# A change to a kernel

A Trainium2 kernel in raw Bass. Each change is traced through the code before it is run; then its result is given, and at the end why.

## The inputs

From the reference program:

~~~python
D_MODEL = 1024
BATCH = 1
SEQ = 256
DEPTH = 2
GRID_W = 64
CTX_LEN = 256
HEAD_DIM = 64
MIX_WIDTH = D_MODEL
RET_WIDTH = MIX_WIDTH // 4
SSD_WIDTH = MIX_WIDTH // 2
NA_WIDTH = MIX_WIDTH - RET_WIDTH - SSD_WIDTH
RET_HEADS = RET_WIDTH // HEAD_DIM
RET_DK = HEAD_DIM
SSD_HEADS = SSD_WIDTH // HEAD_DIM
SSD_HEADDIM = HEAD_DIM
SSD_GROUPS = 2
SSD_STATE = 64
SSD_CONV = 3
NA_HEADS = NA_WIDTH // HEAD_DIM
NA_WIN_ROWS = 8
NA_WIN_COLS = 16
NA_QBLOCK_COLS = 16
NA_KEY_COLS = NA_QBLOCK_COLS + NA_WIN_COLS
SCAN_CHUNK = 128
N_EXPERTS = 16
N_GROUPS = 4
EXPERTS_PER_GROUP = N_EXPERTS // N_GROUPS
TOP_K = 2
D_EXPERT = D_MODEL // 2
ROPE_BASE = 10000.0
EPS = 1e-6
IN_COLS = 4 * RET_WIDTH + 2 * SSD_WIDTH + 2 * SSD_GROUPS * SSD_STATE + 2 * SSD_HEADS + 3 * NA_WIDTH
SSD_XBC = SSD_WIDTH + 2 * SSD_GROUPS * SSD_STATE
SSD_XB = SSD_WIDTH + SSD_GROUPS * SSD_STATE
kernel_name = "hybrid_prefix_retention_ssd_natten_moe"
~~~

The reference program's inputs, by name, type and shape:

~~~text
x: float32 [1, 256, 1024]
c: float32 [1, 1024]
ctx: float32 [1, 256, 1024]
c_ctx: float32 [1024]
w_mod: float32 [2, 1024, 6144]
b_mod: float32 [2, 6144]
norm_mix: float32 [2, 1024]
norm_ffn: float32 [2, 1024]
w_in: float32 [2, 1024, 3088]
w_out: float32 [2, 1024, 1024]
ret_decay_f: float32 [2, 4]
ret_decay_b: float32 [2, 4]
ssd_conv_w: float32 [2, 3, 768]
ssd_conv_b: float32 [2, 768]
ssd_dt_bias_f: float32 [2, 8]
ssd_dt_bias_b: float32 [2, 8]
ssd_a_log_f: float32 [2, 8]
ssd_a_log_b: float32 [2, 8]
ssd_d: float32 [2, 8]
ssd_norm: float32 [2, 512]
na_q_norm: float32 [2, 64]
na_k_norm: float32 [2, 64]
na_rpb: float32 [2, 4, 15, 31]
router_w: float32 [1024, 16]
router_b: float32 [16]
w_gate: float32 [2, 16, 1024, 512]
w_up: float32 [2, 16, 1024, 512]
w_down: float32 [2, 16, 512, 1024]
~~~

## The kernel

This version passes the check below. Parts that the changes do not touch are left out, as marked.

~~~python
from contextlib import ExitStack
from dataclasses import dataclass
import math
import numpy as np
import concourse.bass as bass
from concourse import mybir
F32 = mybir.dt.float32
U32 = mybir.dt.uint32
I32 = mybir.dt.int32
ALU = mybir.AluOpType
ACT = mybir.ActivationFunctionType
AX = mybir.AxisListType
P = 128
D = 1024
KD = D // P
DEPTH = 2
GRID = 64
CTX = 256
SEQ = 256
TOK = CTX + SEQ
NT = TOK // P
HD = 64
RET_H, SSD_H, NA_H = 4, 8, 4
# ... lines 24 to 27 left out
EPS = 1e-6
# ... lines 29 to 38 left out
N_OUT = 2
SLOT = 4096
C_ID, C_LE, C_GT, C_GE, C_LT, C_ONE, C_DRET = (P * i for i in range(7))
# ... lines 42 to 52 left out
def shape_constants():
# ... lines 54 to 64 left out
    for n in range(2):
        t = np.arange(P) + n * P
        for axis, pos in enumerate((t // GRID, t % GRID)):
# ... lines 68 to 78 left out
def trunk(nc, ins, out):
    x, ctx_in = ins["x"], ins["ctx"]
    es = ExitStack()
    with es:
        sems = {}
        def S(name):
            if name not in sems:
                sems[name] = es.enter_context(nc.semaphore(name))
            return sems[name]
        def per_layer(name, l):
            T = len(tiles(l))
            jobs = in_jobs(l)
# ... lines 91 to 97 stand in the diff
                "vw_dve": 6, "st_pe": 6, "h_dve": 6, "mix_tr": KD, "mixT": KD,
                "diag0": len(segs(l)), "row0": len(segs(l)), "diag1": len(segs(l)), "row1": len(segs(l)),
                "ld_rowp": 16, "ld_bias": 16, "ld_nvw": 16, "nv_pe": NT, "nv_act": NT // 2,
            }
            table.update(dict.fromkeys(("sc_pe", "sl_dve", "mret_dve", "v_pool", "y_pe", "comb_dve", "dx_pool", "yz_dve",
                                        "yss_act", "gn_ms", "gn_rs", "na_out"), T))
            table.update(dict.fromkeys(("mf_dve", "mb_pool", "diag_pe"), 2 * T))
            table.update(dict.fromkeys(("s_pe", "mx_dve", "p_act", "pt_pe", "pt_dve", "pv_pe"), NA_H * T))
            table.update({"turn_pe": KD, "turn_act": KD, "f_stored": 16, "chosen_dve": 1, "pos_pe": 1, "rounds_dve": 1, "order_dve": 1})
# ... lines 107 to 113 stand in the diff
        def sb(name, *shape):
            return es.enter_context(nc.sbuf_tensor(name, [P, *shape], F32))
        h = sb("h", NT, D)
        featT = sb("featT", KD, TOK)
        tokA = sb("tokA", NT, D)
        ring = sb("ring", 2, SLOT)
        const = sb("const", N_CONST)
        colp = sb("colp", DEPTH, N_COLP)
        condT = sb("condT", KD, 2)
        silT = sb("silT", KD, 32)
        mod = sb("mod", DEPTH, 48, 2)
        modA = sb("modA", DEPTH, 2, KD, 2)
        rw = sb("rw", KD + 1, NE)
        rb = sb("rb", NE)
        stat = sb("stat", 24)
        stat2 = sb("stat2", 24)
# ... lines 130 to 132 left out
        rounds = es.enter_context(nc.sbuf_tensor("rounds", [P, 2 * DEPTH], I32))
# ... lines 134 to 170 left out
        xpad = carve(6, 2, CTX + 2)
# ... lines 172 to 187 left out
        diag = carve(2, D)
        grow = carve(2, D)
# ... lines 190 to 195 left out
        bias = carve(NA_H, 6, GRID)
# ... lines 197 to 255 left out
        ps = es.enter_context(nc.psum_tensor("ps", [P, 8, 512], F32))
        ident = const[:, C_ID:C_ID + P]
# ... lines 258 to 287 left out
        def tiles(l):
            return list(range(NT)) if l < DEPTH - 1 else [2, 3]
# ... lines 290 to 301 left out
        def cols_needed(l, piece, t):
            full = l < DEPTH - 1 or t >= 2
# ... lines 304 to 311 left out
        def segs(l):
            return [0, 1] if l < DEPTH - 1 else [1]
        def dve_jobs_done(l, name, i):
            jobs = in_jobs(l)
            n = next(n for n, q in enumerate(jobs) if q[0] == name and q[2] == i and q[3] == "D")
# ... lines 317 to 319 left out
        for l in range(DEPTH):
            STREAMS.append([(l, n) for n in range(N_FIRST, N_MOD)]
                           + [(l + 1, n) for n in range(N_FIRST) if l + 1 < DEPTH])
# ... lines 323 to 330 left out
        def mod_copy(l, u):
            if l > 0 and u < mods_in_scan(l):
                return tokA[:, u % 4, 768:768 + mod_width(l)]
            at = 512 * (u % 4)
            return featT.rearrange("p k c -> p (k c)")[:, at:at + mod_width(l)]
# ... lines 336 to 350 left out
        def static_pieces():
            p = []
            for l in range(DEPTH):
                if l == 0:
                    p += [("mod", *q) for q in STREAMS[0]]
                p += [("in", l, n) for n in range(N_IN)]
                p += [("mod", *q) for q in STREAMS[l + 1]]
                p += [("out", l, n) for n in range(N_OUT)]
# ... lines 359 to 362 left out
        def stream_of(piece):
            return next(n for n, q in enumerate(STREAMS) if piece[1:] in q)
# ... lines 365 to 367 left out
        def use_of(piece):
            kind, l, n = piece
            if kind == "mod":
                st = stream_of(piece)
                return "mod_pe", st, (STREAMS[st].index((l, n)) + 1) * 512 // mod_width(st)
            if kind == "in":
                return "in_pe", l, 1 + max(i for i, j in enumerate(in_jobs(l)) if j[0] == IN_PIECES[n][0])
            return "out_pe", l, N_OUT * (len(tiles(l)) - 1) + n + 1
        def before(piece):
            ps_ = static_pieces()
            same = [q for q in ps_[:ps_.index(piece)] if slot_of(q) == slot_of(piece)]
# ... lines 379 to 384 stand in the diff
            T = len(tiles(l))
            return (first * (2 * NT // 4) + n_round * (2 * T // 4) + (q // 4 + 1)) * 16
        def ended(l, first, n_round, n):
# ... lines 388 to 391 left out
        class Plan:
# ... lines 393 to 411 left out
            def unit_of(self, q):
                return next(u for u, qs in enumerate(self.units()) if q in qs)
# ... lines 414 to 425 left out
        PLANS = [Plan(*TIERS[l], ORDERS[l], (NE - 2, NE - 1) if l == DEPTH - 1 else ()) for l in range(DEPTH)]
        assert all(p.small(NE - 1) for p in PLANS)
        for q in PLANS[DEPTH - 1].joined:
            assert PLANS[DEPTH - 1].small(q) and PLANS[DEPTH - 1].ranks[q] == q
# ... lines 430 to 459 left out
        rows_in = [nc.dram_tensor(f"ffn_rows{l}", (P * len(tiles(l)), D), F32, kind="Internal").ap() for l in range(DEPTH)]
        rows_out = [nc.dram_tensor(f"expert_rows{l}", (PLANS[l].no_row() + 1, D), F32, kind="Internal").ap() for l in range(DEPTH)]
        block = es.enter_context(nc.Block())
        @block.sync
        def _(sp):
# ... lines 465 to 481 left out
            def layer_rows(l):
                rp = ins["rowp"]
                sp.dma_start(rowp, bass.AP(rp.tensor, l * N_ROWP, [[0, P], [1, N_ROWP]])).then_inc(S("ld_rowp"), 16)
                sp.dma_start(bias.rearrange("p a b c -> p (a b c)"), ins["bias"][l]).then_inc(S("ld_bias"), 16)
# ... lines 486 to 561 left out
            sp.wait_ge(S("no_row"), 16 * DEPTH)
            for t in range(2):
                sp.wait_ge(S("h_end"), summed(DEPTH - 1, first, R, 1 - t))
# ... lines 565 to 567 left out
        def _(pe):
            mm = nc.tensor.matmul
            tr = nc.tensor.transpose
# ... lines 571 to 580 left out
            def mod_unit(l, u):
                n, c = divmod(u * mod_width(l), 512)
                q = ("mod", *STREAMS[l][n])
# ... lines 584 to 599 left out
            def modulation(l):
                pe.wait_ge(S("sil"), 1)
                for u in range(mod_units(l)):
                    mod_unit(l, u)
# ... lines 604 to 624 stand in the diff
                        w = IN_PIECES[p][2]
                        W = piece(("in", l, p), w)
                    if n == 0 or jobs[n - 1][0] != name and kind != "fold":
# ... lines 628 to 632 left out
                            pe.wait_ge(S("in_dve"), upto("in_dve", l, d))
                    bank = ps[:, n % 4, :]
                    if kind == "f":
# ... lines 636 to 641 stand in the diff
                        for k in range(KD):
                            g = 32 * (k % 4)
                            o = mm(bank[g:g + 32, :], W[:, k, 240:272], featT[:, k, :], start=k < 4, stop=k >= 4)
# ... lines 645 to 648 left out
                    else:
                        lo, hi = cols_needed(l, name, i)
                        for k in range(KD):
                            o = mm(bank[:, lo:hi], featT[:, k, P * i:P * i + P], W[:, k, lo:hi],
# ... lines 653 to 660 left out
            def turn_scan_operands(l):
                pe.wait_ge(S("in_dve"), upto("in_dve", l, dve_jobs_done(l, "ret_qk", NT - 1)))
                for n, f in enumerate((4, 0, 1, 2, 3)):
# ... lines 664 to 667 left out
                    for t in range(NT):
                        i = tr(ps[:, 4 + n % 2, P * t:P * t + P], src[:, P * t:P * t + P], ident)
                    i.then_inc(S("x_tr"), 1)
                for t in range(NT):
# ... lines 672 to 675 left out
                    for b in range(0 if full else 2, 4):
                        i = tr(ps[:, 6 + t % 2, P * b:P * b + P], qk[:, t, P * b:P * b + P], ident)
                    i.then_inc(S("ret_tr"), 1)
            def turn_na_operands(l):
# ... lines 680 to 682 left out
                for t in range(NT):
# ... lines 684 to 687 left out
                    for b in range(0 if full else 2, 4):
                        i = tr(ps[:, 6 + t % 2, P * b:P * b + P], nqk[:, t, P * b:P * b + P], ident)
                    i.then_inc(S("naT_tr"), 1)
            def decay_sums(l):
# ... lines 692 to 694 left out
                for n, (tri, a) in enumerate(((LE, f), (GE, b), (GT, f), (LT, b))):
                    mm(ps[:, 4, 48 * n:48 * n + 48], tri, a, start=True, stop=True)
                mm(ps[:, 4, 192:288], ONE, Aall[:, :, :], start=True, stop=True).then_inc(S("cum_pe"), 1)
            def states(l):
                pe.wait_ge(S("x_evac"), upto("x_evac", l, 5))
                pe.wait_ge(S("ret_evac"), upto("ret_evac", l, NT))
                for n, (d, t) in enumerate(STATE_STEPS):
# ... lines 702 to 774 left out
            def scan(l):
# ... lines 776 to 782 left out
                for n, t in enumerate(tiles(l)):
                    scan_tile(l, n, t)
            def na_values(l, ts):
                pe.wait_ge(S("ld_nvw"), upto("ld_nvw", l, 16))
                for t in ts:
                    for k in range(KD):
                        i = mm(ps[:, 6 + t // 2, 256 * (t % 2):256 * (t % 2) + 256], featT[:, k, P * t:P * t + P], nvw[:, k, :],
                               start=k == 0, stop=k == KD - 1)
                    i.then_inc(S("nv_pe"), 1)
            def attention(l):
                un = att_units(l)
                pe.wait_ge(S("comb_dve"), upto("comb_dve", l, len(tiles(l))))
                def scores(n):
                    t, hd = un[n]
                    s = slice(64 * (hd % 2), 64 * (hd % 2) + 64)
                    keys = TOK if t >= 2 else CTX
# ... lines 799 to 803 left out
                    if lat:
                        j = 2 - 2 * (t - 2)
                        pe.wait_ge(S("ld_bias"), upto("ld_bias", l, 16))
                        i = mm(ps[:, n % 2, CTX:TOK], ident, bias[:, hd, j:j + 4, :], start=False, stop=True)
                    i.then_inc(S("s_pe"), 1)
                def turn(n):
# ... lines 810 to 814 left out
                    for b in range(nk):
                        i = tr(ps[:, 2 + n % 2, P * b:P * b + P], Pm[:, n % 2, P * b:P * b + P], ident)
# ... lines 817 to 844 left out
            def output(l):
                ts = tiles(l)
                pe.wait_ge(S("na_out"), upto("na_out", l, len(ts)))
                for k in range(KD):
                    if k >= 2:
                        pe.wait_ge(S("mixT"), upto("mixT", l, k - 1))
                    for t in ts:
                        i = tr(ps[:, 6 + k % 2, P * t:P * t + P], tokA[:, t, P * k:P * k + P], ident)
# ... lines 853 to 855 left out
                pe.wait_ge(S("mod_evac"), upto("mod_evac", l + 1, 1))
                n = 0
                for half in range(N_OUT):
# ... lines 859 to 864 stand in the diff
                            pe.wait_ge(S("res_dve"), upto("res_dve", l, n - 1))
                        for k in range(KD):
                            i = mm(ps[:, 4 + n % 2, :], featT[:, k, P * t:P * t + P], piece(p)[:, k, :],
# ... lines 868 to 877 stand in the diff
                               start=True, stop=True)
# ... lines 879 to 886 stand in the diff
                for k in range(KD):
                    g = 32 * (k % 4)
                    i = mm(ps[g:g + 32, 0, P * ts[0]:TOK], rw[:, k:k + 2, :], featT[:, k, P * ts[0]:TOK],
# ... lines 890 to 896 left out
            def turn_back(l):
                for k in range(KD):
# ... lines 899 to 902 left out
                    for t in tiles(l):
                        i = tr(ps[:, 4 + k % 4, P * t:P * t + P], featT[:, k, P * t:P * t + P], ident)
# ... lines 905 to 911 left out
            def experts(l):
# ... lines 913 to 922 left out
                def turn_x(r, u):
# ... lines 924 to 926 left out
                    for k in range(KD):
                        o = tr(ps[:, 5 + k // 4, P * (k % 4):P * (k % 4) + P], gathered[u % 2][:, P * k:P * k + P], ident)
# ... lines 929 to 955 left out
                def turn_h(r, q):
# ... lines 957 to 959 left out
                    for b in range(plan.columns(q) // P):
                        o = tr(ps[:, 2, P * b:P * b + P], hp[:, P * b:P * b + P], ident)
# ... lines 962 to 986 left out
                def turn_slots(r):
                    pe.wait_ge(S("row_steps"), r.all * 23 + (n_round * 4 + 26))
                    pe.wait_ge(S("who_dve"), r.heads + (len(units) + 1))
                    for j in range(2):
                        for i in range(T):
                            c = P * (T * j + i)
                            o = tr(ps[:, 7, c:c + P], slot_gate[:, j, i, :], ident)
                    o.then_inc(S("join_pe"), 1)
                def join(r, q):
# ... lines 996 to 998 left out
                    for i in range(T):
                        for half in range(2):
                            s = slice(64 * half, 64 * half + 64)
# ... lines 1002 to 1005 left out
                pe.wait_ge(S("row1"), upto("row1", l, len(segs(l))))
# ... lines 1007 to 1011 left out
                with pe.Fori(0, R) as n_round:
# ... lines 1013 to 1031 left out
                        if plan.joined and q == NE - 4:
                            turn_slots(r)
                    down(r, NE - 1)
                    for q in plan.joined:
# ... lines 1036 to 1049 stand in the diff
                experts(l)
        @block.scalar
        def _(act):
            A = nc.scalar.activation
# ... lines 1054 to 1062 left out
            def mod_rows(l, units):
                for u in units:
                    act.wait_ge(S("mod_pe"), upto("mod_pe", l, u + 1))
                    A(mod_copy(l, u), mod_row(l, u), ACT.Identity).then_inc(S("mod_row"), 1)
            def square_rows(l, which, ts):
                for t in ts:
# ... lines 1069 to 1082 stand in the diff
                    i.then_inc(S(which + "_evac"), 1)
            def project(l):
                jobs = in_jobs(l)
                act.wait_ge(S("pad_zero"), upto("pad_zero", l, 1))
                for n, (name, kind, i, eng) in enumerate(jobs):
# ... lines 1088 to 1099 left out
                    if kind == "f":
                        if l < DEPTH - 1 or i != 5:
                            A(xpad[:, i, :, 1:CTX + 1], heads(bank, 2), ACT.Identity).then_inc(S("in_act"), 1)
                        else:
                            A(xpad[:, i, 1, 1:CTX + 1], bank[:, CTX:TOK], ACT.Identity).then_inc(S("in_act"), 1)
                    elif kind == "dt":
                        A(dtT, bank, ACT.Identity).then_inc(S("in_act"), 1)
                    elif name == "ret_vg":
                        o = A(ret(XV[:, i, :], HD).rearrange("p g (j c) -> p j g c", j=2),
                              bank[:, 0:256].rearrange("p (j g c) -> p j g c", j=2, g=2), ACT.Identity)
                        if i in tiles(l):
                            o = A(tokA[:, i, 0:256], bank[:, 256:512], ACT.Silu)
                        o.then_inc(S("in_act"), 1)
                    else:
                        A(tokA[:, i, 256:768], bank, ACT.Silu).then_inc(S("in_act"), 1)
                    if (name, i) == ("z", tiles(l)[len(tiles(l)) // 2 - 1]):
                        turn_na_operands(l)
            def convolved(l):
                for n, f in enumerate((4, 5, 0, 1, 2, 3)):
                    act.wait_ge(S("conv_dve"), upto("conv_dve", l, n + 1))
                    dst = xT[:, f, :] if f < 4 else BCT[:, f - 4, :]
                    if f == 5 and l == DEPTH - 1:
                        dst = dst[:, CTX:TOK]
# ... lines 1123 to 1130 left out
            def turn_scan_operands(l):
                for n, f in enumerate((4, 0, 1, 2, 3)):
# ... lines 1133 to 1136 left out
                    A(dst, src, ACT.Identity).then_inc(S("x_evac"), 1)
                for t in range(NT):
                    lo = 0 if t in tiles(l) else 2
                    act.wait_ge(S("ret_tr"), upto("ret_tr", l, t + 1))
                    A(retT[:, lo:4, P * t:P * t + P], heads(ps[:, 6 + t % 2, :], 4)[:, lo:4, :],
                      ACT.Identity).then_inc(S("ret_evac"), 1)
            def turn_na_operands(l):
                for t in range(NT):
                    lo = 0 if t in tiles(l) else 2
                    act.wait_ge(S("naT_tr"), upto("naT_tr", l, t + 1))
                    A(naT[:, lo:4, P * t:P * t + P], heads(ps[:, 6 + t % 2, :], 4)[:, lo:4, :],
                      ACT.Identity).then_inc(S("naT_evac"), 1)
            def softplus(l):
# ... lines 1150 to 1152 left out
                link(A(dta[:, :, :], dta[:, :, :], ACT.Exp, scale=-1.0))
                A(dta[:, :, :], dta[:, :, :], ACT.Ln, bias=1.0).then_inc(S("dt_ln"), 1)
            def scan(l):
# ... lines 1156 to 1169 left out
                for n in range(len(ts)):
# ... lines 1171 to 1173 left out
                    A(heads(sq, 2), ssd(line(y2), HD), ACT.Square,
                      accum_out=stat[:, 8 + n:9 + n]).then_inc(S("yss_act"), 1)
# ... lines 1176 to 1178 left out
            def na_values(l):
                for b in range(NT // 2):
                    act.wait_ge(S("nv_pe"), upto("nv_pe", l, 2 * b + 2))
                    A(nav[:, 2 * b:2 * b + 2, :], heads(ps[:, 6 + b, :], 2), ACT.Identity).then_inc(S("nv_act"), 1)
            def attention(l):
                for n, (t, hd) in enumerate(att_units(l)):
                    keys = TOK if t >= 2 else CTX
# ... lines 1186 to 1188 left out
                    A(Pm[:, n % 2, 0:keys], ps[:, n % 2, 0:keys], ACT.Exp, bias=nmx[:, n:n + 1],
                      accum_out=nsum[:, n:n + 1]).then_inc(S("p_act"), 1)
                    mod_rows(l + 1, mod_at(l + 1, "unit", n))
            def mixT(l):
                ts = tiles(l)
                lo, hi = P * ts[0], P * ts[-1] + P
                for k in range(KD):
                    act.wait_ge(S("mix_tr"), upto("mix_tr", l, k + 1))
                    A(featT[:, k, lo:hi], ps[:, 6 + k % 2, lo:hi], ACT.Identity).then_inc(S("mixT"), 1)
            def gate_rows(l, which):
                act.wait_ge(S(f"row{which}_pe"), upto(f"row{which}_pe", l, 1))
                for seg in segs(l):
                    A(grow[:, seg, :], flat(2 * seg, 1024), ACT.Identity).then_inc(S(f"row{which}"), 1)
            def affinities(l):
# ... lines 1203 to 1205 left out
                A(affT[:, P * ts[0]:TOK], ps[:, 0, P * ts[0]:TOK], ACT.Identity).then_inc(S("rt_act"), 1)
            def sigmoids(l):
                ts = tiles(l)
                act.wait_ge(S("rt_tr"), upto("rt_tr", l, 1))
# ... lines 1210 to 1216 stand in the diff
                    A(tokA[:, ts[0]:NT, P * k:P * k + P], heads(ps[:, 4 + k % 4, :], NT)[:, ts[0]:NT, :],
                      ACT.Identity).then_inc(S("turn_act"), 1)
                act.wait_ge(S("turn_act"), upto("turn_act", l, KD))
                act.dma_start(rows_in[l].rearrange("(t p) d -> p t d", p=P), tokA[:, ts[0]:NT, :]
                              ).then_inc(S("f_stored"), 16)
            def experts(l):
# ... lines 1223 to 1228 left out
                def turned_x(r, u):
# ... lines 1230 to 1232 left out
                    A(XT[:, u % 2, :, :], heads(flat(5, 1024), KD), ACT.Identity).then_inc(S("xT_act"), 1)
# ... lines 1234 to 1239 left out
                def turned_h(r, q):
# ... lines 1241 to 1245 left out
                    A(H_[:, 0:n, :], heads(ps[:, 2, 0:P * n], n), ACT.Identity).then_inc(S("hT_act"), 1)
# ... lines 1247 to 1259 left out
                with act.Fori(0, R) as n_round:
# ... lines 1261 to 1263 left out
                    for q in range(NE):
# ... lines 1265 to 1274 left out
                        if plan.joined and q == NE - 4:
                            act.wait_ge(S("join_pe"), n_round * 3 + 1)
                            A(slot_rows.rearrange("p j t s -> p (j t s)"), ps[:, 7, :], ACT.Identity).then_inc(S("slots_act"), 1)
                    if not plan.joined:
                        store(r, NE - 1)
                    for i in range(0 if plan.joined else T):
                        t = t0 + i
                        act.wait_ge(S(f"back{2 * i % 4}"), backs(l, 2 * i, first, n_round))
                        A(tokA[:, t, :], back[2 * i % 4], ACT.Identity, scale=gate2[:, 1, t:t + 1]).then_inc(S("half_act"), 1)
            for l in range(DEPTH):
                if l == 0:
                    act.wait_ge(S("ld_h"), 32)
                square_rows(l, "a", range(NT))
# ... lines 1288 to 1290 left out
                project(l)
                scan(l)
                na_values(l)
# ... lines 1294 to 1300 stand in the diff
                turn_back(l)
                experts(l)
        @block.vector
        def _(dve):
# ... lines 1305 to 1313 left out
            def modulation(l):
                dve.wait_ge(S("ld_colp"), 16 * DEPTH)
                dve.wait_ge(S("mod_turned"), upto("mod_turned", l, 1))
                parts = []
                for m in sorted({m for m, _ in STREAMS[l]}):
                    mine = [n for n, q in enumerate(STREAMS[l]) if q[0] == m]
# ... lines 1320 to 1322 left out
                for m, lo, hi, at in parts:
                    i = V.tensor_tensor(mod[:, m, lo:hi, :], cols[:, at:at + hi - lo, :],
                                        spread(colp[:, m, L_BMOD + lo:L_BMOD + hi], 2), ALU.add)
                after(i, "mod_evac", l, 1)
                for m, lo, hi, at in parts:
                    for which, c in ((0, L_NMIX), (1, L_NFFN)):
                        b = 24 * which + 8
                        if lo <= b < hi:
                            i = V.scalar_tensor_tensor(modA[:, m, which, :, :], mod[:, m, b:b + 8, :], 1.0,
                                                       spread(colp[:, m, c:c + 8], 2), ALU.add, ALU.mult)
                i.then_inc(S("modA"), 1)
            def norm_rows(l, which, ts):
                n = len(ts)
                for m, group in enumerate(norm_groups(ts)):
                    a = slice(group[0], group[-1] + 1)
                    dve.wait_ge(S(which + "_sq"), upto(which + "_sq", l, n if m else n - 1))
                    V.tensor_scalar(stat2[:, a], stat[:, a], 1.0 / D, EPS, ALU.mult, ALU.add
                                    ).then_inc(S(which + "_ms"), 1)
                for m, group in enumerate(norm_groups(ts)):
                    dve.wait_ge(S(which + "_rs"), upto(which + "_rs", l, m + 1))
                    for t in group:
                        V.tensor_scalar(tokA[:, t, :], h[:, t, :], stat2[:, t:t + 1], None, ALU.mult
                                        ).then_inc(S(which + "_hn"), 1)
# ... lines 1346 to 1354 stand in the diff
                    i.then_inc(S(which + "_evac_dve"), 1)
            def project(l):
                jobs = in_jobs(l)
                for n, (name, kind, i, eng) in enumerate(jobs):
                    if eng != "D":
# ... lines 1360 to 1379 left out
            def convolve(l):
                for n, f in enumerate((4, 5, 0, 1, 2, 3)):
                    dve.wait_ge(S("in_act"), upto("in_act", l, n + 1 + (n >= 2)))
                    full = l < DEPTH - 1 or f != 5
                    dst = heads(xT[:, f, :] if f < 4 else BCT[:, f - 4, :], 2)
                    sg = slice(0, 2) if full else slice(1, 2)
                    w = [colp[:, l, L_CW + 3 * f + j:L_CW + 3 * f + j + 1] for j in range(3)]
                    src = [xpad[:, f, sg, j:j + CTX] for j in range(3)]
# ... lines 1388 to 1392 left out
            def na_squares(l):
# ... lines 1394 to 1400 left out
                V.tensor_scalar(rs[:, :, 4:8], rs[:, :, 4:8], 1.0 / HD, EPS, ALU.mult, ALU.add)
                V.tensor_scalar(rs[:, ts[0]:NT, 0:4], rs[:, ts[0]:NT, 0:4], 1.0, HD * EPS, ALU.mult, ALU.add
# ... lines 1403 to 1503 left out
            def scan_tail(l, n):
# ... lines 1505 to 1508 left out
                V.tensor_tensor(y2s, ys, heads(tokA[:, t, 256:768], 2), ALU.mult).then_inc(S("yz_dve"), 1)
# ... lines 1510 to 1517 left out
                V.tensor_scalar(var, var, 1.0 / HD, EPS, ALU.mult, ALU.add)
                dve.wait_ge(S("yss_act"), upto("yss_act", l, n + 1))
                V.tensor_scalar(stat2[:, 20:21], stat[:, 8 + n:9 + n], 1.0 / (SSD_H * HD), EPS, ALU.mult, ALU.add
                                ).then_inc(S("gn_ms"), 1)
            def scan_gate(l, n):
# ... lines 1523 to 1526 left out
                var = heads(stat2[:, 16:20], 2)
                dve.wait_ge(S("gn_rs"), upto("gn_rs", l, n + 1))
                V.scalar_tensor_tensor(heads(tokA[:, t, 256:768], 2), y2s, stat2[:, 20:21],
                                       heads(rowp[:, R_NORM:R_NORM + 512], 2), ALU.mult, ALU.mult)
                link(V.tensor_tensor(yr, yr, spread2(var, HD), ALU.mult))
                g = tokA[:, t, 0:256].rearrange("p (j g c) -> p g j c", j=2, g=2)
# ... lines 1533 to 1544 left out
            def attention(l):
                un = att_units(l)
                def maximum(n):
                    keys = TOK if un[n][0] >= 2 else CTX
# ... lines 1549 to 1558 left out
                def normalise(tile):
                    t = tiles(l)[tile]
                    c = slice(NA_H * tile, NA_H * tile + NA_H)
                    dve.wait_ge(S("pv_pe"), upto("pv_pe", l, NA_H * (tile + 1)))
                    link(V.reciprocal(nrec[:, c], nsum[:, c]))
                    o = V.tensor_tensor(heads(tokA[:, t, 768:1024], NA_H), heads(ps[:, 4 + 2 * (tile % 2), 0:256], NA_H),
# ... lines 1565 to 1575 left out
            def gate_diag(l, which):
                for seg in segs(l):
                    c = 24 * which + 16
                    V.tensor_tensor(heads(diag[:, seg, :], KD), repeat(ident, KD),
                                    spread(mod[:, l, c:c + 8, seg], P), ALU.mult).then_inc(S(f"diag{which}"), 1)
            def residual(l):
                dve.wait_ge(S("row0"), upto("row0", l, len(segs(l))))
# ... lines 1583 to 1585 left out
                for t in ts:
                    for half in range(N_OUT):
                        c = slice(512 * half, 512 * half + 512)
                        dve.wait_ge(S("out_pe"), upto("out_pe", l, n + 1))
# ... lines 1590 to 1595 stand in the diff
                t0 = ts[0]
                dve.wait_ge(S("ld_rb"), 16)
                V.memset(key[:, 0:1], 2.0 ** 20)
                V.memset(key[:, 1:2], 2.0 ** 19)
# ... lines 1600 to 1665 left out
            def assign(l):
# ... lines 1667 to 1700 left out
                V.tensor_scalar(rounds[:, DEPTH + l:DEPTH + l + 1], few[:, 1:2], -1.0, None, ALU.add).then_inc(S("rounds_dve"), 1)
# ... lines 1702 to 1709 left out
            def experts(l):
# ... lines 1711 to 1804 left out
                def add_rows(n_round):
                    for i in range(T):
# ... lines 1807 to 1809 left out
                        V.scalar_tensor_tensor(tokA[:, t, :], back[q % 4], gate2[:, 0, t:t + 1], tokA[:, t, :], ALU.mult, ALU.add
                                               ).then_inc(S("both_dve"), 1)
                        dve.wait_ge(S("both_dve"), ended(l, first, n_round, i + 1))
                        V.tensor_tensor(tokA[:, t, :], tokA[:, t, :], grow[:, t // 2, :], ALU.mult).then_inc(S("gated_dve"), 1)
                        dve.wait_ge(S("gated_dve"), ended(l, first, n_round, i + 1))
                        V.tensor_tensor(h[:, t, :], h[:, t, :], tokA[:, t, :], ALU.add).then_inc(S("h_end"), 1)
                dve.wait_ge(S("row1"), upto("row1", l, len(segs(l))))
# ... lines 1817 to 1854 left out
            for l in range(DEPTH):
                norm_rows(l, "a", range(NT))
# ... lines 1857 to 1860 left out
                na_scale(l)
                scan(l)
                attention(l)
# ... lines 1864 to 1870 stand in the diff
                experts(l)
        @block.gpsimd
        def _(pool):
# ... lines 1874 to 1881 left out
            def rope(l):
                for n, t in enumerate((2, 3)):
# ... lines 1884 to 1890 left out
                    for half in range(2):
                        o, s = slice(16 * half, 16 * half + 16), slice(16 - 16 * half, 32 - 16 * half)
# ... lines 1893 to 1933 left out
            def scan_tail(l, n):
                pool.wait_ge(S("gn_ms"), upto("gn_ms", l, n + 1))
                rsqrt(stat2[:, 16:21], 5).then_inc(S("gn_rs"), 1)
# ... lines 1937 to 1984 left out
            for l in range(DEPTH):
# ... lines 1986 to 1989 left out
                for c in (0, CTX + 1):
                    i = G.memset(xpad[:, :, :, c:c + 1], 0.0)
                i.then_inc(S("pad_zero"), 1)
                for m, group in enumerate(norm_groups(range(NT))):
                    pool.wait_ge(S("a_ms"), upto("a_ms", l, m + 1))
                    rsqrt(stat2[:, group[0]:group[-1] + 1], len(group)).then_inc(S("a_rs"), 1)
# ... lines 1996 to 2005 left out
                for n in range(len(ts)):
                    skip_part(l, n)
                    if n + 1 < len(ts):
# ... lines 2009 to 2015 stand in the diff
_RAW = ["x", "ctx", "router_w", "router_b"]
def _lines(w):
    return np.ascontiguousarray(np.swapaxes(w.reshape(*w.shape[:-2], -1, P, w.shape[-1]), -3, -2)
                                ).reshape(*w.shape[:-2], P, -1)
def _bias(rpb):
# ... lines 2021 to 2024 left out
    out = np.zeros((DEPTH, 2, GRID, NA_H, 6, GRID), np.float32)
# ... lines 2026 to 2028 left out
    return out.reshape(DEPTH, P, -1)
def _layout(i):
# ... lines 2031 to 2035 left out
    for k, n in (("w_mod", N_MOD), ("w_out", N_OUT)):
        w = np.asarray(i[k])
        a[k] = _lines(np.swapaxes(w.reshape(DEPTH, D, n, 512), 1, 2))
    w_in = np.asarray(i["w_in"])
    for n, (_, c, w) in enumerate(IN_PIECES):
        a[f"w_in{n}"] = _lines(w_in[:, :, c:c + w])
    a["bias"] = _bias(np.asarray(i["na_rpb"]))
# ... lines 2043 to 2047 left out
    cw = cw.reshape(DEPTH, 3, 6, P).transpose(0, 3, 2, 1).reshape(DEPTH, P, 18)
# ... lines 2049 to 2052 left out
    qn = np.broadcast_to(g("na_q_norm")[:, None], (DEPTH, NA_H, HD)).reshape(DEPTH, -1)
    kn = np.broadcast_to(g("na_k_norm")[:, None], (DEPTH, NA_H, HD)).reshape(DEPTH, -1)
# ... lines 2055 to 2060 left out
def kernel(**inputs):
# ... lines 2062 to 2067 left out
    out = nc.dram_tensor("out_0", (SEQ, D), F32, kind="ExternalOutput").ap()
    trunk(nc, ins, out)
    r = _run(nc, [arrays], core_ids=[0])
    return r.results[0]["out_0"].reshape(1, SEQ, D)
~~~

## The check

Each version is built for the chip and then run in the instruction-level simulator with its race detector on. The run must end, and the outputs must be finite and agree with the reference within bounds. A version can fail by a data race, a semaphore race, a deadlock, NaN or inf, wrong values, a read of memory that it has not written, or a refusal by the build. The simulator fills memory that was never written with NaN and refuses most reads of bytes that still belong to an earlier tile.

## Change 1, to the kernel above

~~~diff
--- before.py
+++ after.py
@@ -91,7 +91,7 @@
             a, d = emptied(jobs, len(jobs))
             table = {
                 "mod_pe": mod_units(l), "mod_row": mod_units(l), "in_pe": len(jobs), "in_act": a, "in_dve": d, "out_pe": N_OUT * T, "res_dve": N_OUT * T,
-                "a_sq": NT, "a_hn": NT, "a_tr": KD, "a_evac": KD // 2, "a_evac_dve": KD // 2, "f_sq": T, "f_hn": T, "f_tr": KD, "f_evac": KD // 2, "f_evac_dve": KD // 2,
+                "a_sq": NT, "a_hn": NT, "a_tr": KD if l == 0 else 2 * KD, "a_evac": KD // 2, "a_evac_dve": KD // 2, "f_sq": T, "f_hn": T, "f_tr": KD + f_turned(l), "f_evac": (KD + f_turned(l)) // 2, "f_evac_dve": (KD + f_turned(l)) // 2, "f_ms": len(f_groups(l)), "f_rs": len(f_groups(l)),
                 "conv_dve": 6, "conv_act": 6, "x_tr": 5, "x_evac": 5, "ret_tr": NT, "ret_evac": NT, "rope": 2,
                 "na_sq": NT, "na_ss": NT, "na_norm": NT, "naT_tr": NT, "naT_evac": NT,
                 "rf_dve": T + 1, "rb_pool": T + 1, "seg_pe": T + 1, "e_act": T + 1,
@@ -107,7 +107,7 @@
             table.update(dict.fromkeys(("mod_turned", "mod_evac", "modA", "pad_zero", "na_ms", "na_rs",
                                         "dt_abs", "dt_ln", "nA_act", "loga", "cum_pe", "ex_act", "row0_pe",
                                         "row1_pe", "rt_pe", "rt_act", "rt_tr", "rt_sig"), 1))
-            table.update(dict.fromkeys(("a_ms", "a_rs", "f_ms", "f_rs"), 2))
+            table.update(dict.fromkeys(("a_ms", "a_rs"), 2))
             return table[name]
         def upto(name, l, n):
             return n + sum(per_layer(name, m) for m in range(l))
@@ -379,6 +379,10 @@
             return same[-1] if same else None
         def joined_sum(i):
             return flat(5 * i, 1024)
+        def f_groups(l):
+            return [[0, 1], [2], [3]] if l < DEPTH - 1 else [[2], [3]]
+        def f_turned(l):
+            return KD if l < DEPTH - 1 else 0
         def norm_groups(ts):
             return [list(ts)[:-1], list(ts)[-1:]]
         def backs(l, q, first, n_round):
@@ -604,21 +608,27 @@
                     if u == 1:
                         norm_transpose(l, "a", range(NT), range(4))
                 mod_end(l)
+            def tiles_turned(l):
+                for t in range(NT):
+                    pe.wait_ge(S("a_hn"), upto("a_hn", l, t + 1))
+                    for k in range(KD):
+                        i = tr(ps[:, k, P * t:P * t + P], tokA[:, t, P * k:P * k + P], ident)
+                        if t % 2 == 1:
+                            i.then_inc(S("a_tr"), 1)
             def norm_transpose(l, which, ts, blocks=range(KD)):
-                pe.wait_ge(S(which + "_hn"), upto(which + "_hn", l, len(ts)))
+                pe.wait_ge(S(which + "_hn"), upto(which + "_hn", l, len(ts) if which == "a" else len(tiles(l))))
                 if which == "f":
                     pe.wait_ge(S("row1"), upto("row1", l, len(segs(l))))
                 for k in blocks:
                     if k >= 4:
                         name = which + ("_evac" if k % 2 == 0 else "_evac_dve")
-                        pe.wait_ge(S(name), upto(name, l, (k - 4) // 2 + 1))
+                        ahead = f_turned(l) // 2 if which == "f" else 0
+                        pe.wait_ge(S(name), upto(name, l, ahead + (k - 4) // 2 + 1))
                     for j, t in enumerate(ts):
                         i = tr(ps[:, 1 + k % 4, P * t:P * t + P], tokA[:, t, P * k:P * k + P], ident)
                     i.then_inc(S(which + "_tr"), 1)
             def project(l):
                 jobs = in_jobs(l)
-                pe.wait_ge(S("a_evac"), upto("a_evac", l, KD // 2))
-                pe.wait_ge(S("a_evac_dve"), upto("a_evac_dve", l, KD // 2))
                 for n, (name, kind, i, _) in enumerate(jobs):
                     if kind != "fold":
                         p = [q[0] for q in IN_PIECES].index(name)
@@ -636,6 +646,9 @@
                         c = P * (i % 4)
                         lo = 0 if (l < DEPTH - 1 or i != 5) else CTX
                         for k in range(KD):
+                            if n == 0:
+                                evac = "a_evac" if k % 2 == 0 else "a_evac_dve"
+                                pe.wait_ge(S(evac), upto(evac, l, k // 2 + 1))
                             o = mm(bank[:, lo:TOK], W[:, k, c:c + P], featT[:, k, lo:TOK],
                                    start=k == 0, stop=k == KD - 1)
                     elif kind == "dt":
@@ -859,6 +872,8 @@
                     p = ("out", l, half)
                     pe.wait_ge(S(f"piece{slot_of(p)}"), landed(p))
                 for t in ts:
+                    if f_turned(l) and t == ts[-1]:
+                        context_turned(l)
                     for half in range(N_OUT):
                         p = ("out", l, half)
                         if n >= 2:
@@ -868,10 +883,21 @@
                                    start=k == 0, stop=k == KD - 1)
                         i.then_inc(S("out_pe"), 1)
                         n += 1
+            def context_turned(l):
+                pe.wait_ge(S("row0"), upto("row0", l, len(segs(l))))
+                pe.wait_ge(S("f_hn"), upto("f_hn", l, 2))
+                for k in range(KD):
+                    for t in range(2):
+                        c = 256 * (k % 2) + P * t
+                        i = tr(ps[:, k // 2, c:c + P], tokA[:, t, P * k:P * k + P], ident)
+                    i.then_inc(S("f_tr"), 1)
             def gate_rows(l, which):
                 pe.wait_ge(S(f"diag{which}"), upto(f"diag{which}", l, len(segs(l))))
                 if which == 1:
                     pe.wait_ge(S("row0"), upto("row0", l, len(segs(l))))
+                    if f_turned(l):
+                        pe.wait_ge(S("f_evac"), upto("f_evac", l, f_turned(l) // 2))
+                        pe.wait_ge(S("f_evac_dve"), upto("f_evac_dve", l, f_turned(l) // 2))
                 for seg in segs(l):
                     for hf in range(2):
                         i = mm(ps[:, 2 * seg + hf, :], ONE, diag[:, seg, 512 * hf:512 * hf + 512],
@@ -879,8 +905,8 @@
                 i.then_inc(S(f"row{which}_pe"), 1)
             def router(l):
                 ts = tiles(l)
-                pe.wait_ge(S("f_evac"), upto("f_evac", l, KD // 2))
-                pe.wait_ge(S("f_evac_dve"), upto("f_evac_dve", l, KD // 2))
+                pe.wait_ge(S("f_evac"), upto("f_evac", l, (KD + f_turned(l)) // 2))
+                pe.wait_ge(S("f_evac_dve"), upto("f_evac_dve", l, (KD + f_turned(l)) // 2))
                 pe.wait_ge(S("ld_rw"), 16)
                 pe.wait_ge(S("zeroed"), 2)
                 pe.wait_ge(S("row1"), upto("row1", l, len(segs(l))))
@@ -1036,14 +1062,17 @@
                         join(r, q)
             modulation(0)
             for l in range(DEPTH):
-                norm_transpose(l, "a", range(NT), range(4 if l == 0 else 0, KD))
+                if l == 0:
+                    norm_transpose(l, "a", range(NT), range(4, KD))
+                else:
+                    tiles_turned(l)
                 project(l)
                 scan(l)
                 na_values(l, range(NT - 1))
                 attention(l)
                 output(l)
                 gate_rows(l, 1)
-                norm_transpose(l, "f", tiles(l))
+                norm_transpose(l, "f", [2, 3])
                 router(l)
                 turn_back(l)
                 places(l)
@@ -1069,14 +1098,30 @@
                     if which == "a" and l > 0:
                         act.wait_ge(S("h_end"), summed(l - 1, *rounds_run[l - 1], NT - 1 - t))
                     elif which == "f":
-                        act.wait_ge(S("res_dve"), upto("res_dve", l, N_OUT * (t - ts[0] + 1)))
+                        act.wait_ge(S("res_dve"), upto("res_dve", l, N_OUT * (t - tiles(l)[0] + 1)))
                     A(tokA[:, t, :], h[:, t, :], ACT.Square, accum_out=stat[:, t:t + 1]).then_inc(S(which + "_sq"), 1)
+            def context_evac(l):
+                act.wait_ge(S("modA"), upto("modA", l + 1, 1))
+                for k in range(0, KD, 2):
+                    act.wait_ge(S("f_tr"), upto("f_tr", l, k + 1))
+                    A(featT[:, k, 0:CTX], ps[:, k // 2, 256 * (k % 2):256 * (k % 2) + CTX], ACT.Identity,
+                      scale=modA[:, l, 1, k, 0:1], bias=mod[:, l, 24 + k, 0:1]).then_inc(S("f_evac"), 1)
             def norm_evac(l, which, ts):
                 m = 0 if which == "a" else 1
                 act.wait_ge(S("modA"), upto("modA", l + m, 1))
+                if which == "a" and l > 0:
+                    for seg in range(2):
+                        for k in range(0, KD, 2):
+                            act.wait_ge(S("a_tr"), upto("a_tr", l, KD * seg + k + 1))
+                            c = slice(CTX * seg, CTX * seg + CTX)
+                            i = A(featT[:, k, c], ps[:, k, c], ACT.Identity,
+                                  scale=modA[:, l, m, k, seg:seg + 1], bias=mod[:, l, 24 * m + k, seg:seg + 1])
+                            if seg == 1:
+                                i.then_inc(S("a_evac"), 1)
+                    return
                 for k in range(0, KD, 2):
-                    act.wait_ge(S(which + "_tr"), upto(which + "_tr", l, k + 1))
-                    for seg in (segs(l) if which == 'f' else [0, 1]):
+                    act.wait_ge(S(which + "_tr"), upto(which + "_tr", l, (f_turned(l) if which == "f" else 0) + k + 1))
+                    for seg in ([1] if which == "f" else [0, 1]):
                         c = slice(CTX * seg, CTX * seg + CTX)
                         i = A(featT[:, k, c], ps[:, 1 + k % 4, c], ACT.Identity,
                               scale=modA[:, l, m, k, seg:seg + 1], bias=mod[:, l, 24 * m + k, seg:seg + 1])
@@ -1210,7 +1255,7 @@
                 A(aff[:, ts[0]:NT, :], heads(ps[:, 1, NE * ts[0]:NE * NT], len(ts)), ACT.Sigmoid).then_inc(S("rt_sig"), 1)
             def turn_back(l):
                 ts = tiles(l)
-                act.wait_ge(S("f_tr"), upto("f_tr", l, KD))
+                act.wait_ge(S("f_tr"), upto("f_tr", l, KD + f_turned(l)))
                 sigmoids(l)
                 for k in range(KD):
                     act.wait_ge(S("turn_pe"), upto("turn_pe", l, k + 1))
@@ -1294,7 +1339,10 @@
                 attention(l)
                 mixT(l)
                 gate_rows(l, 0)
-                square_rows(l, "f", tiles(l))
+                square_rows(l, "f", tiles(l)[:-1])
+                if f_turned(l):
+                    context_evac(l)
+                square_rows(l, "f", tiles(l)[-1:])
                 gate_rows(l, 1)
                 norm_evac(l, "f", tiles(l))
                 affinities(l)
@@ -1346,9 +1394,19 @@
             def norm_evac(l, which):
                 m = 0 if which == "a" else 1
                 dve.wait_ge(S("modA"), upto("modA", l + m, 1))
+                if which == "a" and l > 0:
+                    for seg in range(2):
+                        for k in range(1, KD, 2):
+                            dve.wait_ge(S("a_tr"), upto("a_tr", l, KD * seg + k + 1))
+                            c = slice(CTX * seg, CTX * seg + CTX)
+                            i = V.tensor_scalar(featT[:, k, c], ps[:, k, c], modA[:, l, m, k, seg:seg + 1],
+                                                mod[:, l, 24 * m + k, seg:seg + 1], ALU.mult, ALU.add)
+                            if seg == 1:
+                                i.then_inc(S("a_evac_dve"), 1)
+                    return
                 for k in range(1, KD, 2):
-                    dve.wait_ge(S(which + "_tr"), upto(which + "_tr", l, k + 1))
-                    for seg in (segs(l) if which == "f" else [0, 1]):
+                    dve.wait_ge(S(which + "_tr"), upto(which + "_tr", l, (f_turned(l) if which == "f" else 0) + k + 1))
+                    for seg in ([1] if which == "f" else [0, 1]):
                         c = slice(CTX * seg, CTX * seg + CTX)
                         i = V.tensor_scalar(featT[:, k, c], ps[:, 1 + k % 4, c], modA[:, l, m, k, seg:seg + 1],
                                             mod[:, l, 24 * m + k, seg:seg + 1], ALU.mult, ALU.add)
@@ -1590,6 +1648,24 @@
                         link(V.tensor_tensor(Pm[:, n % 2, :], grow[:, t // 2, c], ps[:, 4 + n % 2, :], ALU.mult))
                         V.tensor_tensor(h[:, t, c], h[:, t, c], Pm[:, n % 2, :], ALU.add).then_inc(S("res_dve"), 1)
                         n += 1
+                    for m, group in enumerate(f_groups(l)):
+                        if group[-1] == t:
+                            norm_group(l, m, group)
+                    if f_turned(l) and t == ts[-2]:
+                        context_evac(l)
+            def norm_group(l, m, group):
+                a = slice(group[0], group[-1] + 1)
+                dve.wait_ge(S("f_sq"), upto("f_sq", l, group[-1] - tiles(l)[0] + 1))
+                V.tensor_scalar(stat2[:, a], stat[:, a], 1.0 / D, EPS, ALU.mult, ALU.add).then_inc(S("f_ms"), 1)
+                dve.wait_ge(S("f_rs"), upto("f_rs", l, m + 1))
+                for t in group:
+                    V.tensor_scalar(tokA[:, t, :], h[:, t, :], stat2[:, t:t + 1], None, ALU.mult).then_inc(S("f_hn"), 1)
+            def context_evac(l):
+                dve.wait_ge(S("modA"), upto("modA", l + 1, 1))
+                for k in range(1, KD, 2):
+                    dve.wait_ge(S("f_tr"), upto("f_tr", l, k + 1))
+                    V.tensor_scalar(featT[:, k, 0:CTX], ps[:, k // 2, 256 * (k % 2):256 * (k % 2) + CTX],
+                                    modA[:, l, 1, k, 0:1], mod[:, l, 24 + k, 0:1], ALU.mult, ALU.add).then_inc(S("f_evac_dve"), 1)
             def route(l):
                 ts = tiles(l)
                 T = len(ts)
@@ -1864,7 +1940,6 @@
                 modulation(l + 1)
                 gate_diag(l, 0)
                 residual(l)
-                norm_rows(l, "f", tiles(l))
                 norm_evac(l, "f")
                 route(l)
                 assign(l)
@@ -2009,7 +2084,7 @@
                         scan_head(l, n + 1)
                     else:
                         scan_tail(l, n)
-                for m, group in enumerate(norm_groups(ts)):
+                for m, group in enumerate(f_groups(l)):
                     pool.wait_ge(S("f_ms"), upto("f_ms", l, m + 1))
                     rsqrt(stat2[:, group[0]:group[-1] + 1], len(group)).then_inc(S("f_rs"), 1)
                 first, R = experts(l, R if l else 0)
~~~

### Trace

1. The hunks, in order.
- Counts: `a_tr` becomes 16 in layer 1; `f_tr` 16 and `f_evac`/`f_evac_dve` 8 each in layer 0; `f_ms`/`f_rs` follow `f_groups`.
- Helpers: `f_groups` and `f_turned` are added.
- PE: `tiles_turned` (layer 1, all eight banks); `norm_transpose` waits shifted; the `project` entry waits move into job 0.
- PE: `context_turned` (banks 0-3) before the last output tile; extra waits in `gate_rows`, and shifted waits in `router`.
- ACT: `context_evac`, a segment-major "a" evacuation for layer 1, shifted "f" waits, split `square_rows`.
- DVE: the matching evacuations, and `norm_group` inside `residual`.
- Pool: reciprocal roots looped over `f_groups`.

2. Counts. For layer 0 `f_tr` gets 8 from `context_turned` and 8 from `norm_transpose(l, "f", [2, 3])`, which is 16. `f_evac` gets k = 0, 2, 4, 6 twice, which is 8, and the DVE side the same. Layer 1 has 8, 4 and 4. `a_tr` in layer 1 increments only at t = 1 and t = 3, eight times each: 16. `f_ms` is 3 then 2, matching the Pool loop. Every count agrees.

3. Can the layer 0 output phase deadlock? PE does n = 0..5 (tiles 0, 1, 2), where n = 5 waits for `res_dve` 4. DVE after n = 3 enters `norm_group` 0 and waits for `f_sq` 2; ACT squares tiles 0 and 1 after `res_dve` 2 and 4. Pool answers `f_ms` 1 with `f_rs` 1. DVE increments `f_hn` to 2, finishes n = 4 and 5, and normalises tile 2 after `f_sq` 3. PE then passes `f_hn` 2 and turns the context. ACT and DVE drain it, PE does n = 6 and 7, and ACT squares tile 3 at `res_dve` 8. The printed chain advances.

4. Does `context_evac` overwrite `featT[:, k, 0:CTX]` while the output product reads it? Tiles 0 and 1 are read at n = 0..3, before `context_turned` on PE. The Trainium skill's TensorE page says matmuls start and complete in program order, so `f_tr` follows those reads. Tile 3 reads columns 384:512, which are disjoint. The inputs `modA` and `mod` are guarded by `upto("modA", l + 1, 1)`. This closes.

5. Does `norm_group` overwrite `tokA` or read an unfinished `h`? It waits for `f_sq`, which ACT raises after `res_dve` for both halves; `res_dve` follows `out_pe`, itself after all mix transposes. `stat2` is read after `f_rs`. Layer 1 group [2] waits for `f_sq` 1 and [3] for 2. This closes.

6. Are banks 0-3 free when `context_turned` begins? It waits for both `row0` increments, raised by ACT after reading `flat(0,1024)` and `flat(2,1024)`. Afterwards `gate_rows(l, 1)` waits for `f_evac` 4 and `f_evac_dve` 4. Entry and exit are ordered.

7. Within `context_turned`, the output is `ps[:, k // 2, c:c + P]` with `c = 256 * (k % 2) + P * t`. For k = 0 PE writes bank 0 columns 0:256 and raises `f_tr` to 1. ACT waits only for `upto("f_tr", l, k + 1)`, 1 here, and reads `ps[:, 0, 0:256]`. PE goes straight on to k = 1, writing bank 0 columns 256:512 with no wait between. Does anything order these? PE waits for no `f_evac` inside the loop, so nothing does. Both cover all 128 partitions. The bytes are disjoint, but the bank and quadrants are the same.

8. The readers meet as well. After `f_tr` 2, DVE reads `ps[:, 0, 256:512]` for k = 1, with ACT on `ps[:, 0, 0:256]` for k = 0. Neither waits for the other. A middle pair, k = 4 and 5, shares bank 2; the last, 6 and 7, shares bank 3. The Trainium skill's PSUM page says any two different engines in one bank and quadrant at once raise a collision, disjoint columns and read against read included, and asks for guarding by bank and quadrant.

9. `tiles_turned` in layer 1. At t = 1, k = 0, PE raises `a_tr` to 1 of the layer; ACT's seg 0 pass reads `ps[:, 0, 0:256]`. After k = 7, PE waits only for `a_hn` 3, then writes tile 2 into `ps[:, 0, 256:384]`. DVE normalises tiles 0, 1 and 2 in one group, so that wait may already be met while ACT or DVE is still draining seg 0. No `a_evac` is even incremented for seg 0, so PE could not be held by it. Banks 0 to 7 all have this unordered same-bank pair.

10. Layer 1 entry to those eight banks: `a_hn` comes from DVE after its expert work and after `a_sq`, which ACT raises after its own expert work. Earlier bank readers are therefore ordered ahead. This closes.

11. `project` waits. Job 0 writes bank 0 after `a_evac` 1, which covers ACT's seg 1 read of k = 0, bank 0. Each later k waits for its own column block, so all eight are evacuated before job 1 touches bank 1. This needs job 0 to be of kind "f"; `in_jobs` is left out, while `convolve` waiting for `in_act` 1 for block 4 is consistent with it. Nothing printed fails here.

12. `norm_transpose` "f": k = 4 waits for `upto("f_evac", l, 5)` in layer 0, the first evacuation after the context's four, so bank 1 is free. k = 7 waits for `f_evac_dve` 6, matching k = 3. `row1` and all `f_hn` precede it, which frees banks 1-4. ACT overwrites `grow` only after the square of the last tile, thus after `res_dve` 8. These close.

13. Weighing. Values, counts and progress look sound; bytes never overlap unordered. What remains is same-bank access by different engines with no edge between them: PE against ACT and ACT against DVE in `context_turned`/`context_evac`, first met in layer 0, then again in `tiles_turned`. The old evacuation gave ACT and DVE separate banks, `1 + k % 4`. The forecast is a bank conflict reported as a data race; the doubt is whether the detector counts disjoint columns of one bank.

Verdict before the run: it fails with a data race (chance of passing: 36 in 100).

### Result

The version failed with a data race.

~~~text
PsumBankConflict: PSUM bank conflict (core 0): Activation READ(ps) and the earlier PE WRITE(ps) both use PSUM bank 0, partitions 0-31, and nothing orders them: the earlier instruction is PE instruction #1011 and engine Activation is only synchronized with PE instructions through #1009.
Prior Instruction I-2795 :  PE Matmult out=[dt.float32@ps_set+384:[[4096, 128], [1, 128]]] in=[dt.float32@const_set:[[1332, 128], [1, 128]], dt.float32@tokA_set+1152:[[4096, 128], [1, 128]]] start_tensor_calc=True stop_tensor_calc=True is_transpose=True tile_size=(128, 128) tile_position=(0, 0)  update:S[f_tr]++1
Current Instruction I-6993 : ACT Activation wait:S[f_tr]>=1 out=[dt.float32@featT_set:[[4096, 128], [1, 256]]] in=[dt.float32@ps_set:[[4096, 128], [1, 256]], dt.float32@mod_set+48:[[192, 128], [1, 1]], dt.float32@modA_set+16:[[64, 128], [1, 1]], 0] func=ActivationFunctionType.Identity  update:S[f_evac]++1
~~~

## Trying a fix

Steps 7 to 9 found it. PE #1011 is the k = 1, t = 1 transpose at `ps` 384; `f_tr` 1 synchronizes Activation only through #1009, the k = 0, t = 1 one. Repair: one reader per bank, waiting for both its blocks; in layer 1 the second segment gets other banks.

~~~diff
--- before.py
+++ after.py
@@ -384,4 +384,7 @@
         def f_turned(l):
             return KD if l < DEPTH - 1 else 0
+        def turned(k, seg=0):
+            at = CTX * (k // 2 % 2)
+            return ps[:, 4 * seg + 2 * (k // 4) + k % 2, at:at + CTX]
         def norm_groups(ts):
             return [list(ts)[:-1], list(ts)[-1:]]
@@ -613,5 +616,6 @@
                     pe.wait_ge(S("a_hn"), upto("a_hn", l, t + 1))
                     for k in range(KD):
-                        i = tr(ps[:, k, P * t:P * t + P], tokA[:, t, P * k:P * k + P], ident)
+                        c = P * (t % 2)
+                        i = tr(turned(k, t // 2)[:, c:c + P], tokA[:, t, P * k:P * k + P], ident)
                         if t % 2 == 1:
                             i.then_inc(S("a_tr"), 1)
@@ -889,6 +893,5 @@
                 for k in range(KD):
                     for t in range(2):
-                        c = 256 * (k % 2) + P * t
-                        i = tr(ps[:, k // 2, c:c + P], tokA[:, t, P * k:P * k + P], ident)
+                        i = tr(turned(k)[:, P * t:P * t + P], tokA[:, t, P * k:P * k + P], ident)
                     i.then_inc(S("f_tr"), 1)
             def gate_rows(l, which):
@@ -1104,6 +1107,6 @@
                 act.wait_ge(S("modA"), upto("modA", l + 1, 1))
                 for k in range(0, KD, 2):
-                    act.wait_ge(S("f_tr"), upto("f_tr", l, k + 1))
-                    A(featT[:, k, 0:CTX], ps[:, k // 2, 256 * (k % 2):256 * (k % 2) + CTX], ACT.Identity,
+                    act.wait_ge(S("f_tr"), upto("f_tr", l, (k | 2) + 1))
+                    A(featT[:, k, 0:CTX], turned(k), ACT.Identity,
                       scale=modA[:, l, 1, k, 0:1], bias=mod[:, l, 24 + k, 0:1]).then_inc(S("f_evac"), 1)
             def norm_evac(l, which, ts):
@@ -1113,7 +1116,7 @@
                     for seg in range(2):
                         for k in range(0, KD, 2):
-                            act.wait_ge(S("a_tr"), upto("a_tr", l, KD * seg + k + 1))
+                            act.wait_ge(S("a_tr"), upto("a_tr", l, KD * seg + (k | 2) + 1))
                             c = slice(CTX * seg, CTX * seg + CTX)
-                            i = A(featT[:, k, c], ps[:, k, c], ACT.Identity,
+                            i = A(featT[:, k, c], turned(k, seg), ACT.Identity,
                                   scale=modA[:, l, m, k, seg:seg + 1], bias=mod[:, l, 24 * m + k, seg:seg + 1])
                             if seg == 1:
@@ -1398,7 +1401,7 @@
                     for seg in range(2):
                         for k in range(1, KD, 2):
-                            dve.wait_ge(S("a_tr"), upto("a_tr", l, KD * seg + k + 1))
+                            dve.wait_ge(S("a_tr"), upto("a_tr", l, KD * seg + (k | 2) + 1))
                             c = slice(CTX * seg, CTX * seg + CTX)
-                            i = V.tensor_scalar(featT[:, k, c], ps[:, k, c], modA[:, l, m, k, seg:seg + 1],
+                            i = V.tensor_scalar(featT[:, k, c], turned(k, seg), modA[:, l, m, k, seg:seg + 1],
                                                 mod[:, l, 24 * m + k, seg:seg + 1], ALU.mult, ALU.add)
                             if seg == 1:
@@ -1664,6 +1667,6 @@
                 dve.wait_ge(S("modA"), upto("modA", l + 1, 1))
                 for k in range(1, KD, 2):
-                    dve.wait_ge(S("f_tr"), upto("f_tr", l, k + 1))
-                    V.tensor_scalar(featT[:, k, 0:CTX], ps[:, k // 2, 256 * (k % 2):256 * (k % 2) + CTX],
+                    dve.wait_ge(S("f_tr"), upto("f_tr", l, (k | 2) + 1))
+                    V.tensor_scalar(featT[:, k, 0:CTX], turned(k),
                                     modA[:, l, 1, k, 0:1], mod[:, l, 24 + k, 0:1], ALU.mult, ALU.add).then_inc(S("f_evac_dve"), 1)
             def route(l):
~~~

Blocks 0 and 2, 1 and 3, 4 and 6, 5 and 7 share banks, each read by one engine after both are written. In layer 1 the second segment is written to banks 4 to 7 while banks 0 to 3 drain. The final increments of both readers still cover their earlier reads, and no count changes. PE gains no wait, so no new deadlock is expected. The remaining risk is a later fault, or a left-out user of these banks, hidden by the first stop. Chance of passing: 80 in 100.

The patched version passed the check.

The run confirms that the new bank layout and waits pass the check; the patched version was not run on a chip. The patch cures the fault and keeps the whole change. It gives up a small overlap: the first block of a pair can no longer be read while the second is transposed. The `tiles_turned` hunks were never tested alone, so the need for them is not proven by a run. The printed lines show no further place to mend.

## Why change 1 failed

The deciding rule is in the message, same bank and partitions with nothing ordering them, and in the Trainium skill's PSUM page, which guards by bank and quadrant rather than by address. Before the change each bank held one column block, its semaphore rose after the last tile, and PE waited for the evacuation before reusing the bank.

A chip could meet the fault: by that page an overlap raises `PSUM_COLLISION` and readers mostly get wrong data. No chip run is shown.

The trace in hindsight. Step 7 decided it. The result settles the doubt in step 13: the detector does count disjoint columns of one bank. Step 8 (ACT against DVE in one bank) and step 9 (`tiles_turned`, PE against the segment 0 readers) were not reported, and neither was run alone. The patched version has neither: one engine drains each bank, and segment 1 lies in banks 4 to 7, away from segment 0. Step 13 is too wide if its "then again in `tiles_turned`" takes in ACT against DVE: there bank k held only block k, which one engine read, so only PE against that reader was unordered. Step 11 leaned on the left-out `in_jobs`; the passing run shows no fault there.

To carry over. When a change packs two blocks into one PSUM bank or drains a bank by parts, check that any two accesses by different engines to one bank and 32-partition quadrant are ordered, reads against reads included. Against PE writes, a reader can wait for the last write to the bank, or PE can wait for the reader before it writes there again.
